# A change to a kernel

A Trainium2 kernel in Tile for eight cores. Each change is traced through the code before it is run; then its result is given, and at the end why.

## The reference

~~~python
import jax, jax.numpy as jnp
from jax import lax
import numpy as np
D_MODEL = 1024
BATCH = 1
SEQ = 512
DEPTH = 2
CHUNK = 64
SC_WIDTH = D_MODEL // 2
SC_KERNEL = 3
GLA_HEADS = 4
GLA_DK = D_MODEL // 2 // GLA_HEADS
GLA_DV = D_MODEL // GLA_HEADS
GLA_RANK = 16
GLA_GATE_NORM = 16.0
CF_KERNEL = 31
MLP_HIDDEN = 4 * D_MODEL
EPS = 1e-6
GLA_KEY = GLA_HEADS * GLA_DK
GLA_VAL = GLA_HEADS * GLA_DV
AB_SPLIT = (SC_WIDTH, SC_WIDTH, SC_WIDTH, GLA_KEY, GLA_KEY, GLA_VAL, GLA_VAL, GLA_RANK)
AB_IN = sum(AB_SPLIT)
AB_MIX = SC_WIDTH + GLA_VAL
kernel_name = "hybrid_shortconv_gla_conformer_trunk"
def rms_norm(x, g):
    xf = x.astype(jnp.float32)
    y = xf * lax.rsqrt(jnp.mean(jnp.square(xf), axis=-1, keepdims=True) + EPS)
    return (y * g.astype(jnp.float32)).astype(x.dtype)
def layer_norm(x, g, b):
    xf = x.astype(jnp.float32)
    mu = jnp.mean(xf, axis=-1, keepdims=True)
    xc = xf - mu
    y = xc * lax.rsqrt(jnp.mean(jnp.square(xc), axis=-1, keepdims=True) + EPS)
    return (y * g.astype(jnp.float32) + b.astype(jnp.float32)).astype(x.dtype)
def causal_depthwise_conv(x, w):
    K, C = w.shape
    return lax.conv_general_dilated(
        x, w[:, None, :].astype(x.dtype), window_strides=(1,), padding=[(K - 1, 0)],
        dimension_numbers=('NWC', 'WIO', 'NWC'), feature_group_count=C)
def split_cols(z, sizes):
    idx, acc = [], 0
    for s in sizes[:-1]:
        acc += s
        idx.append(acc)
    return jnp.split(z, idx, axis=-1)
def gla_chunked(q, k, v, gk, g_out, norm_g):
    B, T, _ = q.shape
    N = T // CHUNK
    out_dtype = v.dtype
    def heads(t, d):
        return t.reshape(B, N, CHUNK, GLA_HEADS, d).transpose(1, 0, 3, 2, 4).astype(jnp.float32)
    qh = heads(q, GLA_DK) * (GLA_DK ** -0.5)
    kh = heads(k, GLA_DK)
    vh = heads(v, GLA_DV)
    gh = heads(jax.nn.log_sigmoid(gk.astype(jnp.float32)) / GLA_GATE_NORM, GLA_DK)
    causal = jnp.tril(jnp.ones((CHUNK, CHUNK), dtype=bool))[None, None, :, :, None]
    def body(S, inp):
        qc, kc, vc, gc = inp
        b = jnp.cumsum(gc, axis=2)
        b_last = b[:, :, -1, :]
        o_inter = jnp.einsum('bhik,bhkv->bhiv', qc * jnp.exp(b), S)
        diff = b[:, :, :, None, :] - b[:, :, None, :, :]
        decay = jnp.where(causal, jnp.exp(jnp.minimum(diff, 0.0)), 0.0)
        attn = jnp.einsum('bhik,bhijk,bhjk->bhij', qc, decay, kc)
        o = o_inter + jnp.einsum('bhij,bhjv->bhiv', attn, vc)
        S_new = S * jnp.exp(b_last)[..., None] + jnp.einsum(
            'bhjk,bhjv->bhkv', kc * jnp.exp(b_last[:, :, None, :] - b), vc)
        return S_new, o
    S0 = jnp.zeros((B, GLA_HEADS, GLA_DK, GLA_DV), jnp.float32)
    _, o = lax.scan(body, S0, (qh, kh, vh, gh))
    o = o.transpose(1, 0, 3, 2, 4).reshape(B, T, GLA_HEADS, GLA_DV)
    o = rms_norm(o, norm_g) * jax.nn.silu(g_out.astype(jnp.float32).reshape(B, T, GLA_HEADS, GLA_DV))
    return o.reshape(B, T, GLA_VAL).astype(out_dtype)
def shortconv_gla_mixer(h, w_in, w_gk2, b_gk2, w_sc, gla_norm_g, w_out):
    z = h @ w_in
    sc_x, sc_b, sc_c, q, k, v, g_out, gk_lr = split_cols(z, AB_SPLIT)
    y_a = sc_b * causal_depthwise_conv(sc_c * sc_x, w_sc)
    gk = gk_lr @ w_gk2 + b_gk2
    y_b = gla_chunked(q, k, v, gk, g_out, gla_norm_g)
    return jnp.concatenate([y_a, y_b], axis=-1) @ w_out
def conformer_conv(h, w_pw1, b_pw1, w_dw, b_dw, ln_g, ln_b, w_pw2, b_pw2):
    u = h @ w_pw1 + b_pw1
    u1, u2 = jnp.split(u, 2, axis=-1)
    u = u1 * jax.nn.sigmoid(u2)
    d = causal_depthwise_conv(u, w_dw) + b_dw
    d = jax.nn.silu(layer_norm(d, ln_g, ln_b))
    return d @ w_pw2 + b_pw2
def setup_float32(seed: int = 0) -> dict:
    key = jax.random.key(0)
    ks = iter(jax.random.split(key, 32))
    ne = (DEPTH + 1) // 2
    no = DEPTH // 2
    D = D_MODEL
    def nrm(shape, scale):
        return jax.random.normal(next(ks), shape, jnp.float32) * scale
    def gain(shape):
        return 1.0 + nrm(shape, 0.02)
    return {
        "x": nrm((BATCH, SEQ, D), 1.0),
        "norm_mix_pre": gain((DEPTH, D)),
        "norm_mix_post": gain((DEPTH, D)),
        "norm_mlp_pre": gain((DEPTH, D)),
        "norm_mlp_post": gain((DEPTH, D)),
        "ab_w_in": nrm((ne, D, AB_IN), D ** -0.5),
        "gla_w_gk2": nrm((ne, GLA_RANK, GLA_KEY), GLA_RANK ** -0.5),
        "gla_b_gk2": nrm((ne, GLA_KEY), 0.01),
        "sc_w_conv": nrm((ne, SC_KERNEL, SC_WIDTH), SC_KERNEL ** -0.5),
        "gla_norm_g": gain((ne, GLA_DV)),
        "ab_w_out": nrm((ne, AB_MIX, D), AB_MIX ** -0.5),
        "cf_w_pw1": nrm((no, D, 2 * D), D ** -0.5),
        "cf_b_pw1": nrm((no, 2 * D), 0.01),
        "cf_w_dw": nrm((no, CF_KERNEL, D), CF_KERNEL ** -0.5),
        "cf_b_dw": nrm((no, D), 0.01),
        "cf_ln_g": gain((no, D)),
        "cf_ln_b": nrm((no, D), 0.01),
        "cf_w_pw2": nrm((no, D, D), D ** -0.5),
        "cf_b_pw2": nrm((no, D), 0.01),
        "mlp_w1": nrm((DEPTH, D, MLP_HIDDEN), D ** -0.5),
        "mlp_w2": nrm((DEPTH, MLP_HIDDEN, D), MLP_HIDDEN ** -0.5),
    }
def reference_float32(x, norm_mix_pre, norm_mix_post, norm_mlp_pre, norm_mlp_post,
              ab_w_in, gla_w_gk2, gla_b_gk2, sc_w_conv, gla_norm_g, ab_w_out,
              cf_w_pw1, cf_b_pw1, cf_w_dw, cf_b_dw, cf_ln_g, cf_ln_b, cf_w_pw2, cf_b_pw2,
              mlp_w1, mlp_w2):
    for layer in range(DEPTH):
        i = layer // 2
        h = rms_norm(x, norm_mix_pre[layer])
        if layer % 2 == 0:
            y = shortconv_gla_mixer(h, ab_w_in[i], gla_w_gk2[i], gla_b_gk2[i],
                                    sc_w_conv[i], gla_norm_g[i], ab_w_out[i])
        else:
            y = conformer_conv(h, cf_w_pw1[i], cf_b_pw1[i], cf_w_dw[i], cf_b_dw[i],
                               cf_ln_g[i], cf_ln_b[i], cf_w_pw2[i], cf_b_pw2[i])
        x = x + rms_norm(y, norm_mix_post[layer])
        h = rms_norm(x, norm_mlp_pre[layer])
        y = jnp.square(jax.nn.relu(h @ mlp_w1[layer])) @ mlp_w2[layer]
        x = x + rms_norm(y, norm_mlp_post[layer])
    return x
_drawn_inputs = setup_float32
def setup_float32(seed=0):
    import zlib
    import numpy as np
    out = dict(_drawn_inputs(seed))
    spreads = {}
    factors = {'norm_mix_post': 2.914,
     'norm_mlp_pre': 3.347,
     'norm_mlp_post': 10.866,
     'gla_b_gk2': 8.0,
     'gla_norm_g': 5.177,
     'cf_b_pw1': 8.0,
     'cf_b_dw': 5.486,
     'cf_ln_g': 24.762,
     'cf_ln_b': 49.831,
     'cf_b_pw2': 35.471}
    for name, (base, spread) in spreads.items():
        noise = np.random.default_rng([zlib.crc32(name.encode()), seed]).standard_normal(out[name].shape)
        drawn = base * np.exp(spread * noise) if base else spread * noise
        out[name] = __import__('jax').numpy.asarray(drawn.astype(out[name].dtype))
    for name, factor in factors.items():
        out[name] = (out[name] * factor).astype(out[name].dtype)
    return out
def setup_inputs():
    return {k: jnp.asarray(v).astype(jnp.bfloat16) for k, v in setup_float32(0).items()}
def reference(**inputs):
    out = reference_float32(**{k: v.astype(jnp.float32) for k, v in inputs.items()})
    return jax.tree.map(lambda v: v.astype(jnp.bfloat16), out)
~~~

## The kernel

This version passes the check below. Parts that the changes do not touch are left out, as marked.

~~~python
import numpy as np
import concourse.tile as tile
import concourse.bass as bass
from concourse import mybir
from concourse.libnrt import PhysicalAddress, get_dma_mask_from_physical, logical_to_physical_core_id
BF = mybir.dt.bfloat16
F32 = mybir.dt.float32
A = mybir.ActivationFunctionType
Op = mybir.AluOpType
ALL = [list(range(8))]
EPS = 1e-6
def input_shard_spec():
    m = ("core_a", "core_b", "hbm")
    return {
        "mlp_w1": (None, None, m),
        "cf_w_dw": (None, None, m),
        "cf_b_dw": (None, m),
    }
def kernel(tc, ins, outs):
    nc = tc.nc
    class Pinned:
        def __init__(self, eng):
            self.eng = eng
        def __getattr__(self, nm):
            f = getattr(self.eng, nm)
            def call(*a, **k):
                return tc.keep_in_program_order(f(*a, **k))
            return call
    V, S, P, T = Pinned(nc.vector), Pinned(nc.scalar), Pinned(nc.gpsimd), Pinned(nc.tensor)
# ... lines 30 to 52 left out
    with contextlib.ExitStack() as st:
        sb = st.enter_context(tc.sbuf_pool(name="sb", bufs=1))
        pm = st.enter_context(tc.psum_pool(name="pm", bufs=4))
        px = st.enter_context(tc.psum_pool(name="px", bufs=2))
        py = st.enter_context(tc.psum_pool(name="py", bufs=1))
        alias = {"hf1": "hf0", "hf2": "hf0", "xrow": "sg", "oall": "w_p2", "ud0": "rdst2", "ud1": "rdst3", "ud2": "rsrc2", "ud3": "rsrc3", "xc": "of", "sig": "sg", "EqR": "rdst2", "RB2": "rdst3", "ksb": "rsrc2", "kd": "rsrc3", "E2": "Ek", "gsb": "odst0", "gcl": "D", "dgr":"odst1", "xt": "rsrc0", "onesf": "rdst0", "r2b": "junk", "us": "of"}
        def tl(name, shape, dt=BF):
            return sb.tile(shape, dt, name=alias.get(name, name))
        def mm_bank(name="mm"):
            return pm.tile([128, 512], F32, name="mm")
        L = nc.sync
        G = nc.gpsimd
        identf = tl("identf", [128, 128], F32)
        S.dma_start(out=identf[:], in_=ident_d[:])
        vrA = tl("vrA", [8, 128])
        S.dma_start(out=vrA[:], in_=ins["norm_mix_pre"][0:1, :].rearrange("l (c p) -> (l c) p", p=128))
# ... lines 69 to 75 left out
        def gate(t, src):
            if src is not None:
                P.tensor_copy(t, src)
        def wcols(name, off, n, mul, src=None):
            t = tl(name, [128, 8, n])
            gate(t[0:1, 0, 0:1], src)
            L.dma_start(out=t[:], in_=w_in[:, bass.ds(j * mul + off, n)].rearrange("(k p) c -> p k c", p=128))
            return t
# ... lines 84 to 104 left out
        G.dma_start(out=foldf[:], in_=fold_d[:])
        fold = tl("fold", [128, 32])
        for nm, r0 in (("norm_mix_pre", 0), ("norm_mix_post", 16), ("norm_mlp_pre", 32), ("norm_mlp_post", 48)):
            G.dma_start(out=vr[r0:r0 + 16, :], in_=ins[nm][:, :].rearrange("l (c p) -> (l c) p", p=128))
# ... lines 109 to 121 left out
        def load_w1(l, src=None):
            for k in range(0, 8, 4):
                gate(w1[l][0:1, k, 0:1], src)
                L.dma_start(out=w1[l][:, k:k + 4], in_=ins["mlp_w1"][l, k * 128:(k + 4) * 128].rearrange("(k p) c -> p k c", p=128))
        def load_w2(src, k):
            gate(w2[0][0:1, k, 0:1], src)
            L.dma_start(out=w2[0][:, k:k + 2], in_=ins["mlp_w2"][0, bass.ds(pid * 512 + k * 128, 256), :].rearrange("(k p) c -> p k c", p=128))
# ... lines 129 to 149 left out
        def load_p1(src, h):
            gate(w_p1[0:1, h, 0, 0:1], src)
            L.dma_start(out=w_p1[:, h], in_=ins["cf_w_pw1"][0, :, bass.ds(pid * 128 + h * 1024, 128)].rearrange("(k p) c -> p k c", p=128))
        def load_p2(src, k0, k1):
            for k in range(k0, k1, 2):
                gate(w_p2[0:1, k, 0:1], src)
                L.dma_start(out=w_p2[:, k:k + 2], in_=ins["cf_w_pw2"][0, k * 128:(k + 2) * 128].rearrange("(k p) c -> p k c", p=128))
# ... lines 157 to 180 left out
        def warm(n, rhs=None):
            d = mm_bank()
            for _ in range(n):
                T.matmul(d[:], lhsT=onesd[:], rhs=wz[:] if rhs is None else rhs, start=True, stop=True)
        V.tensor_copy(ident[:], identf[:])
        warm(3)
        vpa = px.tile([128, 16], BF, name="sm")
# ... lines 188 to 191 left out
        KK = tl("KK", [128, 4, 4, 64])
        V.memset(KK[:], 0.0)
        at = tl("at", [128, 2, 128])
        V.memset(at[:], 0.0)
        up = tl("up", [128, 30 + 512])
        V.memset(up[:, 0:30], 0.0)
        vec = tl("vec", [128, 128], F32)
        vecb = tl("vecb", [128, 32])
        def bc(col, n=8, w=64):
            return vec[:, col:col + n].unsqueeze(2).broadcast_to([128, n, w])
        def bca(w):
            return veca[:, 0:8].unsqueeze(2).broadcast_to([128, 8, w])
# ... lines 204 to 206 left out
        RB = tl("RB", [128, 258], F32)
# ... lines 208 to 211 left out
        hr = hT[:, :, 2:258]
        def proj(o, w, c0=0, n=128, rhs=None, ks=range(8)):
            for k in ks:
                T.matmul(o, lhsT=w[:, k, c0:c0 + n], rhs=(hr if rhs is None else rhs)[:, k], start=(k == 0), stop=(k == 7), skip_group_check=True)
            return o
        lr_ps = mm_bank()[:, 0:32].rearrange("p (q c) -> p q c", q=2)
        rb_ps = mm_bank()[:, 0:256]
        lrt = tl("lrt", [128, 2, 16])
        tps = []
        for q in range(2):
            S.activation(junk[:], xt[:, q], A.Square, accum_out=ssq[:, q:q + 1])
            tp = px.tile([128, 8, 128], BF, name="sm")
# ... lines 224 to 229 left out
        def evac(q, a, b):
            V.tensor_tensor(out=hT[:, a:b, 2 + q * 128:2 + (q + 1) * 128], in0=tps[q][:, a:b], in1=veca[:, a:b].unsqueeze(2).broadcast_to([128, b - a, 128]), op=Op.mult)
# ... lines 232 to 236 left out
        lrp = px.tile([16, 256], BF, name="sm")
        for q in range(2):
            for k in range(8):
                T.matmul(lr_ps[:, q], lhsT=hr[:, k, q * 128:(q + 1) * 128], rhs=w_lr[:, k], start=(k == 0), stop=(k == 7), skip_group_check=True)
            V.tensor_scalar(out=lrt[:, q], in0=lr_ps[:, q], scalar1=rs[:, q:q + 1], scalar2=None, op0=Op.mult)
            if q == 0:
# ... lines 243 to 246 left out
        V.tensor_tensor(out=dgr[:], in0=identf[:].unsqueeze(1).broadcast_to([128, 2, 128]), in1=rs[:, 0:2].unsqueeze(2).broadcast_to([128, 2, 128]), op=Op.mult)
        vpb = px.tile([128, 2], BF, name="sm")
        T.transpose(vpb[:, 0:1], vrB[:], ident[0:1, 0:1])
        V.tensor_copy(veca[:, 8:9], vpb[:, 0:1])
        gk_ps = mm_bank()[:, 0:256]
        T.matmul(gk_ps, lhsT=wgk2[:], rhs=lrT[:], start=True, stop=True)
        T.matmul(rb_ps, lhsT=onesf[:, 0:128], rhs=dgr[:].rearrange("p q c -> p (q c)"), start=True, stop=True)
        t1 = tl("t1", [128, 256], F32)
        xg = tl("xg", [128, 256], F32)
        S.activation(t1[:], gk_ps, A.Abs, bias=veca[:, 8:9])
        V.tensor_scalar(out=xg[:], in0=gk_ps, scalar1=veca[:, 8:9], scalar2=-160.0, op0=Op.add, op1=Op.max)
        S.activation(t1[:], t1[:], A.Exp, scale=-1.0)
        S.activation(t1[:], t1[:], A.Ln, bias=1.0)
        S.copy(RB[:, 2:258], rb_ps)
        S.activation(junk[0:2], xh[:], A.Square, accum_out=ssq[0:2, 2:3])
        P.tensor_tensor(out=RB2[:], in0=RB[:], in1=RB[:], op=Op.mult)
        k_ps = proj(mm_bank()[:, 0:256], w_k)
        v_ps = mm_bank()[:].rearrange("p (b c) -> p b c", b=2)
        for tb in range(2):
            for k in range(8):
                T.matmul(v_ps[:, tb], lhsT=hr[:, k, tb * 128:(tb + 1) * 128], rhs=w_v[:, k], start=(k == 0), stop=(k == 7), skip_group_check=True)
        vsb = tl("vsb", [128, 2, 256])
        V.scalar_tensor_tensor(out=xg[:], in0=xg[:], scalar=0.0, in1=t1[:], op0=Op.min, op1=Op.subtract)
        ksb = tl("ksb", [128, 256])
        V.tensor_tensor_scan(out=Gt[:, 1:257], data0=onesf[:], data1=xg[:], initial=0.0, op0=Op.mult, op1=Op.add)
        ge16 = tl("ge16", [128, 1], F32)
        V.tensor_scalar(out=ge16[:], in0=Gt[:, 256:257], scalar1=1.0 / 16, scalar2=None, op0=Op.mult)
        V.tensor_tensor(out=ksb[:], in0=k_ps, in1=RB[:, 2:258], op=Op.mult)
# ... lines 275 to 277 left out
        V.tensor_tensor(out=kdE[:], in0=ksb[:], in1=E2[:], op=Op.mult)
        S.activation(rs[0:2, 2:3], ssq[0:2, 2:3], A.Ln, scale=1.0 / 1024, bias=eps[0:2])
        S.activation(rs[0:2, 2:3], rs[0:2, 2:3], A.Exp, scale=-0.5)
        for tb in range(2):
            S.activation(vsb[:, tb], v_ps[:, tb], A.Copy, scale=rs[:, tb:tb + 1])
        q_ps = mm_bank()[:, 0:256]
        kdp = px.tile([128, 2, 128], BF, name="sm")
        for tb in range(2):
# ... lines 286 to 292 left out
        D = tl("D", [128, 256], F32)
        sm = tl("sm_", [128, 132], F32)
        V.tensor_tensor(out=D[:].rearrange("p (m i) -> p m i", i=16), in0=Gm, in1=ref.unsqueeze(2).broadcast_to([128, 16, 16]), op=Op.subtract)
        kdET = tl("kdET", [128, 2, 128])
        V.tensor_copy(kdET[:], kdp[:])
        s_ps = py.tile([128, 256], F32, name="acc1")
# ... lines 299 to 305 left out
        def c44(x):
            return x.unsqueeze(2).broadcast_to([128, 4, 4])
        def s4(o):
            return sm[:, o:o + 16].rearrange("p (c s) -> p c s", c=4)
        V.tensor_tensor(out=s4(0), in0=refc, in1=c44(gs), op=Op.subtract)
        V.tensor_tensor(out=s4(16), in0=c44(ge), in1=refc, op=Op.subtract)
        Sout = tl("Sout", [128, 256])
        V.tensor_copy(Sout[:], s_ps[:])
        V.tensor_copy(sm[:, 48:64], ref)
        V.tensor_tensor(out=sm[:, 128:132], in0=ge, in1=gs, op=Op.subtract)
        V.tensor_tensor(out=sm[:, 64:128].rearrange("p (c s r) -> p c s r", c=4, s=4), in0=refc.unsqueeze(3).broadcast_to([128, 4, 4, 4]), in1=refc.unsqueeze(2).broadcast_to([128, 4, 4, 4]), op=Op.subtract)
        V.tensor_scalar(out=sm[:, 64:128], in0=sm[:, 64:128], scalar1=0.0, scalar2=None, op0=Op.min)
        V.memset(sm[:, 32:48], 0.0)
        S.activation(sm[:], sm[:], A.Exp, scale=1.0 / 16)
        S.activation(Eq[:], D[:], A.Exp, scale=1.0 / 16)
        er, el, erX, ec = sm[:, 0:16], sm[:, 16:32], sm[:, 48:64], sm[:, 128:132]
        dfac = sm[:, 64:128].rearrange("p (c s r) -> p c s r", c=4, s=4)
        def sub(x):
            return x[:].rearrange("p (m i) -> p m i", i=16)
        def b16(x):
            return x.unsqueeze(2).broadcast_to([128, 16, 16])
        kk = tl("kk", [128, 256])
        V.tensor_tensor(out=kk[:], in0=ksb[:], in1=Ek[:], op=Op.mult)
        kd = tl("kd", [128, 256])
        V.tensor_tensor(out=sub(kd), in0=sub(kk), in1=b16(el), op=Op.mult)
        kk4 = kk[:].rearrange("p (c s i) -> p c s i", c=4, s=4)
        g_ps = [mm_bank()[:, 0:256], mm_bank()[:, 0:256]]
        gsb = tl("gsb", [128, 2, 256], F32)
        gcl = tl("gcl", [128, 256], F32)
        sgt = tl("sgt", [128, 2, 256], F32)
        def gate_half(b):
            V.tensor_tensor(out=gsb[:, b], in0=g_ps[b], in1=RB[:, 2:258], op=Op.mult)
            V.tensor_scalar(out=gcl[:], in0=gsb[:, b], scalar1=-40.0, scalar2=None, op0=Op.max)
            S.activation(sgt[:, b], gcl[:], A.Exp, scale=-1.0)
            S.activation(sgt[:, b], sgt[:, b], A.Ln, bias=1.0)
            S.activation(sgt[:, b], sgt[:, b], A.Exp, scale=-1.0)
        proj(g_ps[0], w_g, 0)
        vps = px.tile([128, 128], BF, name="sm")
        T.transpose(vps[:], vr[:], ident[:])
        S.copy(vec[:], vps[:])
        S.copy(vecb[:], vps[:, 96:128])
        gate_half(0)
        qq = tl("qq", [128, 256])
        EqR = tl("EqR", [128, 256], F32)
        V.tensor_tensor(out=EqR[:], in0=Eq[:], in1=RB[:, 2:258], op=Op.mult)
        V.scalar_tensor_tensor(out=qq[:], in0=q_ps, scalar=float(128 ** -0.5), in1=EqR[:], op0=Op.mult, op1=Op.mult)
        kdp = px.tile([128, 2, 128], BF, name="sm")
# ... lines 353 to 356 left out
        tph = px.tile([128, 8, 2], BF, name="sm")
# ... lines 358 to 360 left out
        V.scalar_tensor_tensor(out=hT[:, :, 0:2], in0=tph[:], scalar=flags[:, 0:1], in1=bca(2), op0=Op.mult, op1=Op.mult)
        qb = tl("qb", [128, 256])
        V.tensor_tensor(out=sub(qb), in0=sub(qq), in1=b16(er), op=Op.mult)
        dg3 = tl("dg3", [128, 3, 128])
        Srx = tl("Srx", [128, 8, 256])
        with tc.collective(replica_groups=ALL, shared_outs=[Srx[:]], sems=1) as cc:
            inc = cc.remote_dma_broadcast_einops(Srx[:], Sout[:], remote_sem=cc.sems[0], repeat="R p f -> S p R f")
            qx = tl("qx", [128, 256])
            for s in range(4):
                if s == 1:
                    w_sb = wcols("w_sb", 512, 128, 128, Sout[0:1, 0:1])
                    for c0, c1 in ((0, 1), (1, 3)):
                        gate(w_o[0:1, c0, 0:1], Sout[0:1, 0:1])
                        src = ins["ab_w_out"][0, bass.ds(j * 128, 128), :].rearrange("(k p) c -> p k c", p=128) if c0 == 0 else ins["ab_w_out"][0, bass.ds(j * 256 + 512, 256), :].rearrange("(k p) c -> p k c", p=128)
                        L.dma_start(out=w_o[:, c0:c1], in_=src)
                P.tensor_tensor(out=KK[:, s, :, 0:16 * (s + 1)].rearrange("p c (s i) -> p c s i", i=16), in0=kk4[:, :, 0:s + 1],
                                in1=dfac[:, :, s, 0:s + 1].unsqueeze(3).broadcast_to([128, 4, s + 1, 16]), op=Op.mult)
# ... lines 378 to 396 left out
        HV = (slice(0, 4), slice(4, 8))
        def bk(r, n=4):
            return r[:].unsqueeze(1).broadcast_to([128, n, 64])
        def prep(gcol):
            S.activation(sqx[:], xres[:], A.Square)
            S.mul(xb2[:], xres[:], 2.0)
            if gcol is not None:
                V.tensor_tensor(out=xg2[:], in0=xres[:], in1=bc(gcol), op=Op.mult)
        def prep_pe():
            ps = px.tile([128, 64], F32, name="sm")
            for k in range(8):
                T.matmul(ps[:], lhsT=onesd[:], rhs=sqx[:, k], start=(k == 0), stop=(k == 7))
            S.copy(sx2[:], ps[:])
        e4 = tl("e4", [128, 2, 64], F32)
        def norms(ys2, gpost, gpre, homog, early):
            ps1 = px.tile([128, 64], F32, name="sm")
            if homog:
                T.matmul(ps1[:], lhsT=identf[:], rhs=e4[:, 0], start=True, stop=False)
            for a, b, y in ys2:
                if b == 8:
# ... lines 417 to 421 left out
                if early:
                    (P if a < 6 else V).tensor_tensor(out=st2[:, a:b, 0], in0=xb2[:, a:b], in1=yg[:, a:b], op=Op.mult)
                    if a < 6:
                        S.activation(st2[:, a:b, 1], yg[:, a:b], A.Square)
                for k in range(a, b):
                    T.matmul(ps1[:], lhsT=onesd[:], rhs=sq[:, k], start=(k == 0 and not homog), stop=(k == 7))
            if homog:
                S.activation(lg[:], ps1[:], A.Ln)
            else:
                S.activation(lg[:], ps1[:], A.Ln, bias=eps[:])
            S.activation(r1[:], lg[:], A.Exp, scale=-0.5)
# ... lines 433 to 435 left out
        def stat_mm(ps2, a, b):
            for k in range(a, b):
                T.matmul(ps2[:], lhsT=onesd[:], rhs=st2[:, k], start=(k == 0), stop=(k == 7))
        def stat_sum(ps2):
            V.tensor_tensor(out=m1[:], in0=ps2[:, 0], in1=r1[:], op=Op.mult)
            V.tensor_tensor(out=m2[:], in0=ps2[:, 1], in1=r1q[:], op=Op.mult)
            V.tensor_tensor(out=m1[:], in0=m1[:], in1=sx2[:], op=Op.add)
            V.tensor_tensor(out=m1[:], in0=m1[:], in1=m2[:], op=Op.add)
        Sb = tl("Sb", [128, 3, 256])
        u02 = mm_bank()[:].rearrange("p (b c) -> p b c", b=2)
        u1 = mm_bank()[:, 0:256]
        T.matmul(u02[:, 0], lhsT=kdT[0:64, 0], rhs=vsb[0:64, 0], start=True, stop=True, skip_group_check=True)
        T.matmul(u1, lhsT=kdT[64:128, 0], rhs=vsb[64:128, 0], start=True, stop=True, skip_group_check=True)
        T.matmul(u02[:, 1], lhsT=kdT[0:64, 1], rhs=vsb[0:64, 1], start=True, stop=True, skip_group_check=True)
        at_ps = px.tile([128, 2, 64], F32, name="sm")
        for c in range(4):
            pb = (c % 2) * 64
            for s in range(4):
                T.matmul(at_ps[pb:pb + 64, c // 2, s * 16:(s + 1) * 16], lhsT=KK[:, s, c], rhs=qq[:, c * 64 + s * 16:c * 64 + (s + 1) * 16], start=True, stop=True)
        sx = proj(mm_bank()[:, 0:258], w_sx, rhs=hT)
        sxs = tl("sxs", [128, 258], F32)
        S.copy(Sb[:, 0], u02[:, 0])
        gate_half(1)
        for h in range(2):
# ... lines 460 to 462 left out
        V.tensor_scalar(out=Sin[:], in0=Srx[:, bass.ds(vj, 1), :].rearrange("p a f -> p (a f)"), scalar1=flags[:, 0:1], scalar2=None, op0=Op.mult)
        V.scalar_tensor_tensor(out=Sb[:, 1], in0=Sb[:, 0], scalar=ec[:, 1:2], in1=u1, op0=Op.mult, op1=Op.add)
        V.scalar_tensor_tensor(out=Sb[:, 2], in0=Sb[:, 1], scalar=ec[:, 2:3], in1=u02[:, 1], op0=Op.mult, op1=Op.add)
        sc_ps = mm_bank()[:, 0:258]
        proj(sc_ps, w_sc, rhs=hT, ks=range(6))
        o_ps = [py.tile([128, 256], F32, name=f"acc{b}") for b in range(2)]
        for b in range(2):
            for tb in range(2):
                T.matmul(o_ps[b][:, tb * 128:(tb + 1) * 128], lhsT=vsb[:, tb, b * 128:(b + 1) * 128], rhs=at[:, tb], start=(tb == 0), stop=False, skip_group_check=True)
                for c in (2 * tb, 2 * tb + 1):
                    if c:
                        T.matmul(o_ps[b][:, c * 64:(c + 1) * 64], lhsT=Sb[:, c - 1, b * 128:(b + 1) * 128], rhs=qb[:, c * 64:(c + 1) * 64], start=False, stop=False, skip_group_check=True)
        load_w1(0, Srx[0:1, 0, 0:1])
        load_w2(Srx[0:1, 0, 0:1], 0)
# ... lines 477 to 482 left out
        V.tensor_tensor(out=sxs[:], in0=sx, in1=RB2[:], op=Op.mult)
        for b in range(2):
            T.matmul(o_ps[b][:], lhsT=Sin[:, b * 128:(b + 1) * 128], rhs=qx[:], start=False, stop=True, skip_group_check=True)
        sc = proj(sc_ps, w_sc, rhs=hT, ks=range(6, 8))
        osq = tl("osq", [128, 2, 256])
# ... lines 488 to 493 left out
        V.tensor_tensor(out=cx[:], in0=sc, in1=sxs[:], op=Op.mult)
        sb_ps = mm_bank()[:, 0:256]
        proj(sb_ps, w_sb, ks=range(4))
        oms = px.tile([128, 256], F32, name="sm")
# ... lines 498 to 502 left out
        S.activation(orr[:], orr[:], A.Exp, scale=-0.5)
        ya = mm_bank()[:, 0:256]
        for i in range(3):
            T.matmul(ya, lhsT=dg3[:, i], rhs=cx[:, i:i + 256], start=(i == 0), stop=(i == 2))
        sbs = tl("sbs", [128, 256], F32)
        V.tensor_tensor(out=sbs[:], in0=sb_ps, in1=RB[:, 2:258], op=Op.mult)
        ys = tl("ys", [128, 3, 256])
        V.tensor_tensor(out=ys[:, 1], in0=of[:, 0], in1=orr[:], op=Op.mult)
        V.tensor_tensor(out=ys[:, 0], in0=ya, in1=sbs[:], op=Op.mult)
        V.tensor_tensor(out=ys[:, 2], in0=of[:, 1], in1=orr[:], op=Op.mult)
        nag = [0]
        def fused(ys2, gpost, gpre, gnext, nwarm, homog, loads, extra=lambda: None, early=None):
            n = nag[0]
            nag[0] += 1
            kp = ((0, 1), (1, 3), (3, 5), (5, 8)) if early else ((0, 1), (1, 3), (3, 8))
            hs = tl(f"hs{n}", [128, 8, 64])
            hfa = tl(f"hf{n}", [128, 8 * 8 * 64])
# ... lines 520 to 524 left out
            def stats():
                ps2 = px.tile([128, 2, 64], F32, name="sm")
                stat_mm(ps2, 0, 8)
                stat_sum(ps2)
            def update():
                V.tensor_tensor(out=tb_[:], in0=yg[:], in1=bk(r1, 8), op=Op.mult)
                V.tensor_tensor(out=xres[:], in0=xres[:], in1=tb_[:], op=Op.add)
            with tc.collective(replica_groups=ALL, shared_outs=outs_, sems=len(kp) + (1 if early else 0)) as cc:
                norms(ys2, gpost, gpre, homog, early)
                incs = []
# ... lines 535 to 542 left out
                if early:
                    stats()
                    S.activation(r2[:], m1[:], A.Ln, bias=eps[:])
                    S.activation(r2[:], r2[:], A.Exp, scale=-0.5)
                    inc = cc.remote_dma_broadcast_einops(r2b[:], r2[:], remote_sem=cc.sems[-1], repeat="R p t -> S p R t")
                    S.preload_act_table_set("sigmoid_and_others")
                    loads(r2[0:1, 0:1])
                    update()
                else:
                    V.tensor_tensor(out=st2[:, :, 0], in0=xb2[:], in1=yg[:], op=Op.mult)
                    S.activation(st2[:, :, 1], yg[:], A.Square)
                warm(nwarm, sq[:].rearrange("p k t -> p (k t)"))
                extra()
                if not early:
                    loads(hs[0:1, 7, 0:1])
                for i, (a, b, dst) in enumerate(hf):
                    cc.wait_inc(cc.sems[i], incs[i], acquire=[dst])
                    if early:
                        early(hf[i])
                if early:
                    cc.wait_inc(cc.sems[-1], inc, acquire=[r2b[:]])
            def after():
                if not early:
                    stats()
                    S.activation(e4[:], m1[:].unsqueeze(1).broadcast_to([128, 2, 64]), A.Square, scale=EPS ** 0.5, bias=eps15[:])
                    if gnext is not None:
                        update()
                if gnext is not None:
                    prep(gnext)
            return (r2b if early else hf), after
        PIECES = ((0, 4), (4, 6), (6, 7), (7, 8))
        def reduce_scatter(make, loads):
            accs = [py.tile([128, 4, 64], F32, name=f"acc{h}") for h in range(2)]
            src = [tl(f"rsrc{i}", [128, 8, b - a, 64]) for i, (a, b) in enumerate(PIECES)]
            dst = [tl(f"rdst{i}", [128, 8, b - a, 64]) for i, (a, b) in enumerate(PIECES)]
            with tc.collective(replica_groups=ALL, shared_outs=[d[:] for d in dst], sems=len(PIECES)) as cc:
                incs = []
                for i, (a, b) in enumerate(PIECES):
                    for cb in range(a, b):
                        if cb == 0:
                            pre = [mm_bank(), mm_bank()]
                            for hbs in (range(3), range(3, 4)):
                                for q in range(2):
                                    make(q, pre[q], hbs)
                        elif cb > 1:
                            ps = mm_bank()
                            make(cb, ps, range(4))
                        if cb < 2:
                            ps = pre[cb]
                        o, pv = src[i][:, :, cb - a], ps[:].rearrange("p (s t) -> p s t", s=8)
                        if cb % 2:
                            S.copy(o, pv)
                        else:
                            V.tensor_copy(o, pv)
                    incs.append(cc.remote_dma_broadcast_einops(dst[i][:], src[i][:], remote_sem=cc.sems[i], rearrange="R p S c t -> S p R c t"))
                loads(src[-1][0:1, 0, 0, 0:1])
                for i, (a, b) in enumerate(PIECES):
                    cc.wait_inc(cc.sems[i], incs[i], acquire=[dst[i][:]])
                    if i >= 2:
                        accs.append(pm.tile([128, 4, 64], F32, name="mm"))
                    for r in range(8):
                        T.matmul(accs[i][:, 0:b - a], lhsT=ident[:], rhs=dst[i][:, r], start=(r == 0), stop=(r == 7), skip_group_check=True)
            return [(a, b, accs[i][:, 0:b - a]) for i, (a, b) in enumerate(PIECES)]
        def hidden(l, hf, after, sent=None):
            u = sb.tile([128, 4, 512], BF, name="u")
            banks = [mm_bank() for _ in range(4)]
            for a, b, src in hf:
                if b == 8:
                    after()
                for hb in range(4):
                    for k in range(a, b):
                        T.matmul(banks[hb][:], lhsT=w1[l][:, k, hb * 128:(hb + 1) * 128], rhs=src[:, :, k - a, :], start=(k == 0), stop=(k == 7))
            for hb in range(4):
                ur = sb.tile([128, 512], F32, name="ur", bufs=2)
                for t in ((0, 512),) if hb < 3 else ((0, 256), (256, 512)):
                    t = slice(*t)
                    S.activation(ur[:, t], banks[hb][:, t], A.Relu)
                    V.tensor_tensor(out=u[:, hb, t], in0=ur[:, t], in1=ur[:, t], op=Op.mult)
                if sent is not None:
                    sent(hb, u[:, hb])
            return u
        def mlp(l, hf, after, loads):
            u = hidden(l, hf, after)
            def make(cb, ps, hbs):
                if cb == 2:
                    prep_pe()
                for hb in hbs:
                    T.matmul(ps[:], lhsT=w2[l][:, hb, cb * 128:(cb + 1) * 128], rhs=u[:, hb], start=(hb == 0), stop=(hb == 3))
            return reduce_scatter(make, loads)
        def mlp_rows(hf, after):
            ud = [tl(f"ud{i}", [128, 8, 64]) for i in range(4)]
            yps = [py.tile([128, 256], F32, name=f"acc{q}") for q in range(2)]
            with tc.collective(replica_groups=ALL, shared_outs=[x[:] for x in ud], sems=4) as cc:
                incs = []
                def sent(hb, uu):
                    incs.append(cc.remote_dma_broadcast_einops(ud[hb][:], uu.rearrange("p (s t) -> p s t", s=8), remote_sem=cc.sems[hb], rearrange="R p S t -> S p R t"))
                u = hidden(1, hf, after, sent)
                load_w2f(len(w2q), u[0:1, 3, 511:512])
                for hb in range(4):
                    cc.wait_inc(cc.sems[hb], incs[hb], acquire=[ud[hb][:]])
                    for q in range(2):
                        for r in range(8):
                            for ch in range(2):
                                T.matmul(yps[q][64 * ch:64 * ch + 64, :], lhsT=ud[hb][:, r], rhs=w2f[hb, r][:, 512 * ch + 256 * q:512 * ch + 256 * q + 256],
                                         start=(hb == 0 and r == 0), stop=(hb == 3 and r == 7), skip_group_check=True, tile_position=(0, 64 * ch))
            return yps
        xrp = px.tile([128, 8, 64], BF, name="sm")
        for k in range(8):
            T.transpose(xrp[:, k], xr[:, k * 128:(k + 1) * 128], ident[0:64, 0:64])
        accs = [py.tile([128, 4, 2, 32], F32, name=f"acc{h}") for h in range(2)]
        OP = ((0, 4), (4, 6), (6, 8))
        osrc = [tl(f"osrc{i}", [128, 8, b - a, 32]) for i, (a, b) in enumerate(OP)]
        odst = [tl(f"odst{i}", [128, 8, b - a, 32]) for i, (a, b) in enumerate(OP)]
        V.tensor_copy(xres[:], xrp[:])
        S.activation(sqx[:], xres[:], A.Square)
        with tc.collective(replica_groups=ALL, shared_outs=[d[:] for d in odst], sems=3) as cc:
            incs = []
            for i, (a, b) in enumerate(OP):
                for c0 in range(a, b, 2):
                    ps = mm_bank()
                    for c in range(2):
                        for w in (1, 0, 2):
                            T.matmul(ps[:, c * 256:(c + 1) * 256], lhsT=w_o[:, w, (c0 + c) * 128:(c0 + c + 1) * 128], rhs=ys[:, w], start=(w == 1), stop=(w == 2))
                    pv = ps[:].rearrange("p (c s t) -> p c s t", c=2, s=8)
                    ov = osrc[i][:, :, c0 - a:c0 - a + 2].rearrange("p s c t -> p c s t")
                    if c0 in (2, 6):
                        S.copy(ov, pv)
                    else:
                        V.tensor_copy(ov, pv)
                    if c0 == 0:
                        V.tensor_tensor(out=xg2[:], in0=xres[:], in1=bc(32), op=Op.mult)
                    if c0 == 2:
                        S.mul(xb2[:], xres[:], 2.0)
                incs.append(cc.remote_dma_broadcast_einops(odst[i][:], osrc[i][:], remote_sem=cc.sems[i], rearrange="R p S c t -> S p R c t"))
            prep_pe()
            warm(2)
            for i, (a, b) in enumerate(OP):
                cc.wait_inc(cc.sems[i], incs[i], acquire=[odst[i][:]])
                for h in range(2):
                    for r in range(4):
                        T.matmul(accs[a // 4][:, a % 4:a % 4 + b - a, h], lhsT=ident[:], rhs=odst[i][:, 4 * h + r], start=(r == 0), stop=(r == 3), skip_group_check=True)
                if i == 0:
                    warm(2)
        load_w2(odst[2][0:1, 0, 0, 0:1], 2)
        def loads(src):
            load_p1(src, 0)
            load_p1(src, 1)
            load_p2(src, 0, 8)
            load_w1(1, src)
        hf, after = fused([(a, b, accs[a // 4][:, a % 4:a % 4 + b - a].rearrange("p c h t -> p c (h t)")) for a, b in OP], 16, 32, 8, 8, False, loads)
        diag = tl("diag", [128, 31, 32])
        pairm = tl("pairm", [128, 128], F32)
        grow = tl("grow", [128, 512])
        bp2 = tl("bp2", [1, 1024])
        def after_diag():
            after()
            P.tensor_copy(fold[:], foldf[:])
            P.tensor_tensor(out=diag[:], in0=fold[:].unsqueeze(1).broadcast_to([128, 31, 32]), in1=vecb[:, 1:32].unsqueeze(2).broadcast_to([128, 31, 32]), op=Op.mult)
            P.dma_start(out=pairm[:], in_=pair_d[:])
            for ch in range(2):
                P.dma_start(out=grow[64 * ch:64 * ch + 64, :], in_=ins["norm_mlp_post"][1:2, ch * 512:(ch + 1) * 512].broadcast_to([64, 512]))
            P.dma_start(out=bp2[:], in_=ins["cf_b_pw2"][:, :])
        ysum = mlp(0, hf, after_diag, lambda src: load_w2f(1, src))
        ups = []
        def pw1(piece):
            a, b, src = piece
            if not a:
                ups.extend((mm_bank(), mm_bank()))
            for q in (1, 0):
                for k in range(a, b):
                    T.matmul(ups[q][:], lhsT=w_p1[:, q, k], rhs=src[:, :, k - a, :], start=(k == 0), stop=(k == 7))
        r2b, after = fused(ysum, 48, 8, 40, 4, True, lambda src: load_w2f(5, src), early=pw1)
        sig = tl("sig", [128, 2, 8, 32], F32)
        late = after
        def tv(ps, h):
            return ps[:].rearrange("p (r h t) -> p h r t", r=8, h=2)[:, h]
        cps = [[mm_bank()[:, 0:256] for _ in range(4)], [px.tile([128, 256], F32, name="sm") for _ in range(2)] + [py.tile([128, 256], F32, name=f"acc{h}") for h in range(2)]]
        cev = tl("cev", [128, 2, 4, 256])
        dsrc = tl("dsrc", [128, 8, 2, 32])
        ddst = tl("ddst", [128, 8, 64])
        with tc.collective(replica_groups=ALL, shared_outs=[ddst[:]], sems=1) as cc:
            us = tl("us", [128, 2, 8, 32], F32)
            for h in range(2):
                V.tensor_tensor(out=sig[:, h], in0=tv(ups[1], h), in1=r2b[:, :, 32 * h:32 * h + 32], op=Op.mult)
                S.activation(sig[:, h], sig[:, h], A.Sigmoid, bias=vec[:, 95:96])
            for h in range(2):
                V.tensor_tensor(out=us[:, h], in0=tv(ups[0], h), in1=r2b[:, :, 32 * h:32 * h + 32], op=Op.mult)
            for h in range(2):
                V.scalar_tensor_tensor(out=up[:, 30 + 256 * h:286 + 256 * h].rearrange("p (r t) -> p r t", t=32), in0=us[:, h], scalar=vec[:, 94:95], in1=sig[:, h], op0=Op.add, op1=Op.mult)
            S.preload_act_table_set("natural_log_exp_and_others")
            late()
            for h in range(2):
                for t in range(31):
                    for g in range(4):
                        c = t % 4
                        T.matmul(cps[h][g][32 * c:32 * c + 32, :], lhsT=diag[32 * g:32 * g + 32, t, :], rhs=up[32 * g:32 * g + 32, t + 256 * h:t + 256 * h + 256],
                                 start=(t < 4), stop=(t >= 27), skip_group_check=True, tile_position=(32 * g, 32 * c))
                for g in range(4):
                    (S.copy if g % 2 else V.tensor_copy)(cev[:, h, g], cps[h][g])
            dps = [mm_bank()[:, 0:256] for h in range(2)]
            for h in range(2):
                for g in range(4):
                    T.matmul(dps[h][32 * g:32 * g + 32, :], lhsT=fold[:], rhs=cev[:, h, g], start=True, stop=True, skip_group_check=True, tile_position=(0, 32 * g))
            V.tensor_scalar(out=dsrc[:, :, 0], in0=dps[0].rearrange("p (s t) -> p s t", s=8), scalar1=vec[:, 96:97], scalar2=None, op0=Op.add)
            S.activation(dsrc[:, :, 1], dps[1].rearrange("p (s t) -> p s t", s=8), A.Identity, bias=vec[:, 96:97])
            prep_pe()
            inc = cc.remote_dma_broadcast_einops(ddst[:], dsrc[:].rearrange("p s h t -> p s (h t)"), remote_sem=cc.sems[0], rearrange="R p S t -> S p R t")
            load_w2f(9, dsrc[0:1, 0, 0, 0:1])
            cc.wait_inc(cc.sems[0], inc, acquire=[ddst[:]])
        xo_ps = mm_bank()
        for cb in range(8):
            ch = cb // 4
            T.matmul(xo_ps[64 * ch:64 * ch + 64, (cb % 4) * 128:(cb % 4) * 128 + 128], lhsT=xres[:, cb], rhs=identf[:], start=True, stop=True, skip_group_check=True, tile_position=(0, 64 * ch))
        xrow = tl("xrow", [128, 512], F32)
        S.copy(xrow[:], xo_ps[:])
        warm(2)
        mu = px.tile([128, 64], F32, name="sm")
        for k in range(8):
            T.matmul(mu[:], lhsT=onesd[:], rhs=ddst[:, k], start=(k == 0), stop=(k == 7))
        vps_ = px.tile([128, 64], F32, name="sm")
        for h in range(2):
            S.activation(sq[:, HV[h]], ddst[:, HV[h]], A.Square)
            for k in range(4 * h, 4 * h + 4):
                T.matmul(vps_[:], lhsT=onesd[:], rhs=sq[:, k], start=(k == 0), stop=(k == 7))
        mu2 = tl("mu2", [128, 64], F32)
        mus = tl("mus", [128, 64], F32)
        V.tensor_copy(mus[:], mu[:])
        V.tensor_tensor(out=mu2[:], in0=mus[:], in1=mus[:], op=Op.mult)
        xc = tl("xc", [128, 8, 64], F32)
        V.tensor_tensor(out=xc[:, HV[0]], in0=ddst[:, HV[0]], in1=bk(mus), op=Op.subtract)
        V.tensor_tensor(out=mu2[:], in0=vps_[:], in1=mu2[:], op=Op.subtract)
        V.tensor_scalar(out=mu2[:], in0=mu2[:], scalar1=0.0, scalar2=None, op0=Op.max)
        V.tensor_tensor(out=xc[:, HV[1]], in0=ddst[:, HV[1]], in1=bk(mus), op=Op.subtract)
        rl = tl("rl", [128, 64], F32)
        S.activation(rl[:], mu2[:], A.Ln, bias=eps[:])
        S.activation(rl[:], rl[:], A.Exp, scale=-0.5)
        V.tensor_tensor(out=xc[:, HV[0]], in0=xc[:, HV[0]], in1=bc(64, 4), op=Op.mult)
        P.tensor_tensor(out=xc[:, HV[1]], in0=xc[:, HV[1]], in1=bc(68, 4), op=Op.mult)
        accs = [py.tile([128, 4, 64], F32, name=f"acc{h}") for h in range(2)]
        for c in range(8):
            T.matmul(accs[c // 4][:, c % 4], lhsT=bp2[:, c * 128:(c + 1) * 128], rhs=ones1[:], start=(c % 4 == 0), stop=False, skip_group_check=True)
        warm(10)
        sl = tl("sl", [128, 8, 64])
        for h in range(2):
            V.tensor_tensor(out=xc[:, HV[h]], in0=xc[:, HV[h]], in1=bk(rl), op=Op.mult)
            V.tensor_tensor(out=xc[:, HV[h]], in0=xc[:, HV[h]], in1=bc(72 + 4 * h, 4), op=Op.add)
            S.activation(sl[:, HV[h]], xc[:, HV[h]], A.Silu)
            for c in range(8):
                for k in range(4 * h, 4 * h + 4):
                    T.matmul(accs[c // 4][:, c % 4], lhsT=w_p2[:, k, c * 128:(c + 1) * 128], rhs=sl[:, k], start=False, stop=(k == 7), skip_group_check=True)
        S.preload_act_table_set("natural_log_exp_and_others")
        r1r = tl("r1r", [128, 1], F32)
        def rows():
            yt = mm_bank()
            rp = px.tile([128, 1], F32, name="sm")
            for ch in range(2):
                T.matmul(rp[64 * ch:64 * ch + 64], lhsT=r1[0:1, :], rhs=identf[0:1, 0:1], start=True, stop=True, skip_group_check=True, tile_position=(0, 64 * ch))
            for cb in range(8):
                ch = cb // 4
                T.matmul(yt[64 * ch:64 * ch + 64, (cb % 4) * 128:(cb % 4) * 128 + 128], lhsT=yg[:, cb], rhs=ident[:], start=True, stop=True, skip_group_check=True, tile_position=(0, 64 * ch))
            V.tensor_copy(r1r[:], rp[:])
            V.scalar_tensor_tensor(out=xrow[:], in0=yt[:], scalar=r1r[:], in1=xrow[:], op0=Op.mult, op1=Op.add)
        hf, after = fused([(4 * i, 4 * i + 4, x[:]) for i, x in enumerate(accs)], 24, 40, None, 8, False, lambda src: load_w2f(3, src), rows)
        yps = mlp_rows(hf, after)
        sqr = tl("sqr", [128, 512])
        ss = tl("ss", [128, 2], F32)
        rr = tl("rr", [128, 1], F32)
        ygr = tl("ygr", [128, 512], F32)
        sps = px.tile([128, 1], F32, name="sm")
        T.matmul(sps[:], lhsT=e4[0:1].rearrange("p a t -> p (a t)"), rhs=identf[0:1, 0:1], start=True, stop=False)
        for q in range(2):
            S.activation(sqr[:, q * 256:(q + 1) * 256], yps[q][:], A.Square, accum_out=ss[:, q:q + 1])
            V.tensor_tensor(out=ygr[:, q * 256:(q + 1) * 256], in0=yps[q][:], in1=grow[:, q * 256:(q + 1) * 256], op=Op.mult)
            T.matmul(sps[:], lhsT=pairm[:], rhs=ss[:, q:q + 1], start=False, stop=(q == 1))
        S.activation(rr[:], sps[:], A.Ln)
        S.activation(rr[:], rr[:], A.Exp, scale=-0.5)
        oall = tl("oall", [128, 2, 8, 256])
        P.memset(oall[:, :, 1:8], 0.0)
        with tc.collective(replica_groups=ALL, shared_outs=[oall[:]], sems=2) as cc:
            for h in range(2):
                V.scalar_tensor_tensor(out=oall[:, h, 0], in0=ygr[:, h * 256:(h + 1) * 256], scalar=rr[:], in1=xrow[:, h * 256:(h + 1) * 256], op0=Op.mult, op1=Op.add)
            for arm in tc.SwitchCoreId([mybir.EngineType.Pool], n=512):
                rank = arm.logical % 8
                cores = [PhysicalAddress.from_phys(logical_to_physical_core_id(arm.logical - rank + r, arm.node_id_4), node_id=arm.node_id_4) for r in range(8)]
                if rank == 0:
                    cc.wait_entry_barrier(synchronizes=[])
                masks = [get_dma_mask_from_physical(c.phys, cores[0].phys) for c in cores]
                for h in range(2):
                    if rank:
                        cc.remote_dma(oall[:, h, rank], oall[:, h, 0], remote_sem=cc.sems[h], pid=cores[0].pnc, routing_id=arm.pa.rid, dma_engine_mask=masks[rank])
                    else:
                        cc.wait_inc(cc.sems[h], sum(bin(m).count("1") for m in masks[1:]), acquire=[oall[:, h, 1:8]])
        for h in range(2):
            for ch in range(2):
                for q in range(2):
                    p0 = ch * 64 + q * 32
                    c0 = ch * 512 + h * 256
                    (L if q else nc.scalar).dma_start(out=out[0, q * 256:(q + 1) * 256, c0:c0 + 256].rearrange("(r t) c -> t r c", t=32), in_=oall[p0:p0 + 32, h])
~~~

## The check

Each version is built for the chip and then run in the instruction-level simulator with its race detector on. The run must end, and the outputs must be finite and agree with the reference within bounds. A version can fail by a data race, a semaphore race, a deadlock, NaN or inf, wrong values, a read of memory that it has not written, or a refusal by the build. The simulator fills memory that was never written with NaN and refuses most reads of bytes that still belong to an earlier tile. Tile gives a tile its slot at its first write; tiles of one tag take their slots in the order in which the code first writes them, while other ready work may be reordered; a deadlock over slots is found when the kernel is built. The race detector takes semaphore waits and drains, with what follows from them, as order. Queue order serves between TensorE's matmuls and transposes, except in the row-tile case below; on another engine it does not order a compute instruction's write after an earlier compute instruction's read, whatever the distance. It also counts as data races, when nothing orders them, two engines on one PSUM bank and 32-partition quadrant, reads included; two matmuls from different row tiles of one tiling mode into one bank and quadrant; and two Pool instructions in which different Q7 cores both read or both write the same 16 partitions, the cores being counted from each operand's start partition. A wait on an engine's compute instruction covers its earlier compute instructions. Most reads of SBUF or PSUM bytes last written under another tensor's name are refused, padding included.

## Change 1, to the kernel above

~~~diff
--- before.py
+++ after.py
@@ -716,8 +716,8 @@
         late = after
         def tv(ps, h):
             return ps[:].rearrange("p (r h t) -> p h r t", r=8, h=2)[:, h]
-        cps = [[mm_bank()[:, 0:256] for _ in range(4)], [px.tile([128, 256], F32, name="sm") for _ in range(2)] + [py.tile([128, 256], F32, name=f"acc{h}") for h in range(2)]]
-        cev = tl("cev", [128, 2, 4, 256])
+        cps = [mm_bank() for _ in range(4)]
+        cev = tl("cev", [128, 4, 512])
         dsrc = tl("dsrc", [128, 8, 2, 32])
         ddst = tl("ddst", [128, 8, 64])
         with tc.collective(replica_groups=ALL, shared_outs=[ddst[:]], sems=1) as cc:
@@ -731,18 +731,18 @@
                 V.scalar_tensor_tensor(out=up[:, 30 + 256 * h:286 + 256 * h].rearrange("p (r t) -> p r t", t=32), in0=us[:, h], scalar=vec[:, 94:95], in1=sig[:, h], op0=Op.add, op1=Op.mult)
             S.preload_act_table_set("natural_log_exp_and_others")
             late()
-            for h in range(2):
-                for t in range(31):
+            for t0, t1, c0, n in ((0, 12, 0, 256), (0, 12, 256, 256), (12, 31, 0, 512)):
+                for t in range(t0, t1):
                     for g in range(4):
                         c = t % 4
-                        T.matmul(cps[h][g][32 * c:32 * c + 32, :], lhsT=diag[32 * g:32 * g + 32, t, :], rhs=up[32 * g:32 * g + 32, t + 256 * h:t + 256 * h + 256],
+                        T.matmul(cps[g][32 * c:32 * c + 32, c0:c0 + n], lhsT=diag[32 * g:32 * g + 32, t, :], rhs=up[32 * g:32 * g + 32, t + c0:t + c0 + n],
                                  start=(t < 4), stop=(t >= 27), skip_group_check=True, tile_position=(32 * g, 32 * c))
-                for g in range(4):
-                    (S.copy if g % 2 else V.tensor_copy)(cev[:, h, g], cps[h][g])
-            dps = [mm_bank()[:, 0:256] for h in range(2)]
+            for g in range(4):
+                (S.copy if g % 2 else V.tensor_copy)(cev[:, g], cps[g][:])
+            dps = [py.tile([128, 256], F32, name=f"acc{h}")[:] for h in range(2)]
             for h in range(2):
                 for g in range(4):
-                    T.matmul(dps[h][32 * g:32 * g + 32, :], lhsT=fold[:], rhs=cev[:, h, g], start=True, stop=True, skip_group_check=True, tile_position=(0, 32 * g))
+                    T.matmul(dps[h][32 * g:32 * g + 32, :], lhsT=fold[:], rhs=cev[:, g, 256 * h:256 * h + 256], start=True, stop=True, skip_group_check=True, tile_position=(0, 32 * g))
             V.tensor_scalar(out=dsrc[:, :, 0], in0=dps[0].rearrange("p (s t) -> p s t", s=8), scalar1=vec[:, 96:97], scalar2=None, op0=Op.add)
             S.activation(dsrc[:, :, 1], dps[1].rearrange("p (s t) -> p s t", s=8), A.Identity, bias=vec[:, 96:97])
             prep_pe()
~~~

### Trace

1. The hunks, in order.
   - `cps` changes from eight 256-column views (four `mm`, two `sm`, `acc0`, `acc1`) to four whole `mm` banks, one per `g`. `cev` goes from [128, 2, 4, 256] to [128, 4, 512], under the same name.
   - The loop over `h` becomes passes `(0, 12, 0, 256), (0, 12, 256, 256), (12, 31, 0, 512)` over taps and columns. `start=(t < 4)` and `stop=(t >= 27)` keep their text. The output is `cps[g][32c:32c+32, c0:c0+n]`, and the rhs is a slice of `up`.
   - The copies into `cev` move after all passes, one per bank.
   - `dps` moves from two `mm` banks to `acc0` and `acc1`. The fold rhs becomes `cev[:, g, 256*h:256*h+256]`.

2. Slots of tag `mm`: do four new banks fit with `bufs=4`? `pw1` holds two (`ups`). They are read by `sig[:, h]` and `us[:, h]`, which stand before the convolution, and neither reader needs `cps`. So two banks are freed by reads already in flight. The `mm` accumulators of the preceding `reduce_scatter` are read in `norms` (partly left out), earlier in program order. The old code also took four `mm` banks for `cps[0]` at this point. The next `mm` request is `xo_ps`, first written after the collective; it waits on a `cev` copy, and that copy needs only the convolution. No cycle appears.

3. Tags `acc0` and `acc1`: `dps` now takes them. The former holders are the `accs` of `ysum`, consumed in `norms` before `after()` is returned. The later holders are `accs` for the pointwise output, first written by `bp2` matmuls after `ddst` has been awaited. The readers of `dps` are the two writes into `dsrc`, which precede the send. Release before reuse is therefore possible.

4. Tag `sm`: two allocations vanish. `prep_pe()` still takes one `sm` tile, read by `S.copy(sx2[:], ps[:])`, then `mu` and `vps_` follow. Fewer claims on two slots cannot add a wait here.

5. Shapes. `up` is [128, 542]. The first pass reads columns 0 to 255 at t=0 and 11 to 266 at t=11. The second reads 256 to 511 at t=0 and 267 to 522 at t=11. The last reads 12 to 523 at t=12 and 30 to 541 at t=30, ending exactly at the edge. The output of the last pass is 512 fp32, which is 2048 bytes, one bank. `cev` has 2048 elements per partition in both forms.

6. Are the rhs bytes written before they are read? `V.memset(up[:, 0:30], 0.0)` covers the head, and the two `scalar_tensor_tensor` instructions cover 30 to 285 and 286 to 541. Both are issued before the convolution under the same tile, so Tile's dependency supplies the waits.

7. Do row tiles meet in one bank? The row tile is `32 * g` and the bank is `cps[g]`, so one bank receives from one row tile only. Different `c` values go to different quadrants as column tiles. The fold uses row position 0 throughout with K=128, and `dps[h]` quadrants are `32 * g`. No two row tiles share a bank and quadrant.

8. Do two engines meet in one bank? Each `cps[g]` is read by one engine, ScalarE for odd g and VectorE for even g, after the last matmul into it. `dps[0]` is read by VectorE and `dps[1]` by ScalarE, from separate tiles. `cev[:, g]` has disjoint bytes for each engine, and the fold reads wait on each copy. The operands are legal: PSUM reads by VectorE and ScalarE, with an SBUF destination.

9. Written bits. Question: do the passes keep the partial sums? Take bank `cps[0]`, quadrant 0 (c=0), whose taps are 0, 4, 8, 12, 16, 20, 24, 28.
   - First pass, columns 0 to 255: t=0 has `start=True`. It clears the bits of the bank's quadrant, writes tap 0 and sets bits 0 to 255. Taps 4 and 8 add. The columns hold taps 0+4+8.
   - Second pass, columns 256 to 511: t=0 again has `start=True`. The Trainium skill's page "PSUM — Partial Sum Buffer" states that such a matmul clears the bits over the whole 2 KiB bank on the quadrants it writes, whichever columns it addresses, leaving data in place. So bits 0 to 255 become clear, and only 256 to 511 are set. Taps 4 and 8 add in the right half.
   - Third pass, columns 0 to 511: t=12 has `start=False`. Where the bit is set it adds, and where clear it overwrites. Columns 256 to 511 become 0+4+8+12. Columns 0 to 255 become tap 12 alone.
   - Taps 16, 20, 24 and 28 then add in both halves.

10. The other quadrants. c=1 starts at t=1, c=2 at t=2 and c=3 at t=3, in both early passes. The second-pass start of each clears its own quadrant's left half in the same way. At t=12, 13, 14 and 15 the left halves are overwritten. Hence for every g the left half loses taps 0 to 11 and keeps 12 to 30, that is 19 of 31. The right half is complete.

11. Could reordering hide this? The matmuls are issued through `T`, pinned to program order, and that page says matmuls complete in program order. The second pass therefore always follows the first and precedes the third. `skip_group_check=True` asks for the group check to be skipped, so the overlapping groups need not be refused.

12. Are the results finite and far off? The overwritten columns contain genuine sums, so no NaN enters. `fold` sums the four quadrants, so `dps[0]` lacks 12 taps for all channels in 256 of 512 positions. The weights are of equal spread over the 31 taps, so about 39 percent of the variance goes missing. The layer norm rescales but does not restore it. `cf_ln_g` near 25 and the post norm near 3 carry the difference into `x` at full size.

13. Weighing: space, order, bank sharing and bounds all close in steps 2 to 8. The one fault found is certain on every schedule: the second `start=True` pass in each bank and quadrant strips the bits of the first half's partial sums, and tap 12 and its neighbours overwrite them. The forecast is a run that ends, with finite outputs that are wrong for half the positions.

Verdict before the run: it gives wrong values (chance of passing: 3 in 100).

### Result

The version gave wrong values.

~~~text
AssertionError: relative error 1.095304e-01 > 2e-2
assert 0.10953041537647301 < 0.02
~~~

## Trying a fix

Steps 9 and 10 found this fault: the relative error 1.095304e-01 against 2e-2 is the left half of `cps[g]` losing taps 0 to 11. A repair must start each bank and quadrant once, in the first pass, which leaves the right half's bits clear.

~~~diff
--- before.py
+++ after.py
@@ -737,5 +737,5 @@
                         c = t % 4
                         T.matmul(cps[g][32 * c:32 * c + 32, c0:c0 + n], lhsT=diag[32 * g:32 * g + 32, t, :], rhs=up[32 * g:32 * g + 32, t + c0:t + c0 + n],
-                                 start=(t < 4), stop=(t >= 27), skip_group_check=True, tile_position=(32 * g, 32 * c))
+                                 start=(t < 4 and c0 == 0), stop=(t >= 27), skip_group_check=True, tile_position=(32 * g, 32 * c))
             for g in range(4):
                 (S.copy if g % 2 else V.tensor_copy)(cev[:, g], cps[g][:])
~~~

The first pass starts taps 0 to 3, one per quadrant, and each start clears all 512 columns' bits there. In the second pass those taps overwrite the right half, later taps add, and the third pass adds to both halves. Slots, shapes and engines stay as before. The remaining risk is a second value error hidden beneath the first, but `cev` and the fold index the same columns, so it is small. Chance of passing: 95 in 100.

The patched version passed the check.

The pass confirms that one start per bank and quadrant gives right values, with no second value error beneath the first; the patched version was not run on a chip. The patch cures the fault in its single line and gives up nothing of the change: four whole banks, the three passes and `dps` in `acc0` and `acc1` all stay. It adds no wait. The try's "must" is too strict: zeroing the banks with VectorE first and giving no matmul a start would also keep the sums on trn2.

## Why change 1 failed

The rule is the one in the Trainium skill's page "PSUM — Partial Sum Buffer": a start clears the written bits of its whole bank on the quadrants it writes, and a later matmul without start overwrites there. Before the change each half had its own bank, so `start=(t < 4)` was safe. A chip would be harmed: the page records this clearing as measured on trn2, with no error raised. This kernel on a chip: not run.

The trace in hindsight. Step 9 decided it by following the written bits of `cps[0]`, quadrant 0, through three passes; step 10 carried it to the other quadrants, and its count of 19 kept taps recounts correctly. The result settles the question in step 11: with `skip_group_check=True` the overlapping groups were not refused.

Step 3 stands in program order: `fused` calls `norms(ys2, gpost, gpre, homog, early)` before it returns the function `after`, which `late()` calls later. The printed `for a, b, y in ys2:` in `norms` walks the accumulators of `ysum`, but the lines that read `y` are left out. Steps 2 and 3 lean on `norms`, which is partly left out; the patched version keeps their slot layout and passed. Step 12's "about 39 percent" is 12 of 31, correct as a share of taps; its effect on the output was an estimate. Steps 12 and 13 overstate the reach of the fault. Taps 0 to 11 at output column i read `up` columns i to i + 11, and columns 0 to 29 of `up` are zero. Columns 0 to 18 of the left half therefore lose only zeros and keep their right values, columns 19 to 29 lose between one and eleven nonzero taps, and only columns 30 to 255 lose all twelve. The wrong positions are 237 of 512, not half of them.

To carry over. When accumulation groups are merged into one PSUM bank and quadrant, follow the written bits through every matmul with start: a second start clears the first group's bits in columns it never addresses, and the next matmul without start overwrites that partial sum.
